# A change to a kernel

A Trainium2 kernel in raw Bass. Each change is traced through the code before it is run; then its result is given, and at the end why.

## The inputs

From the reference program:

~~~python
D_MODEL = 1024
BATCH = 1
SEQ = 256
DEPTH = 2
CTX_LEN = 256
GRID_W = 64
W_FOURIER = D_MODEL // 2
N_FOURIER_GROUPS = 4
W_SSM = D_MODEL // 2
SSM_GROUP = 16
N_SSM_GROUPS = W_SSM // SSM_GROUP
SSM_STATE = 64
DT_MIN = 1e-3
DT_MAX = 1e-1
D_FF = ((8 * D_MODEL // 3 + 255) // 256) * 256
N_EXPERTS = 8
TOP_K = 2
D_FF_EXPERT = 7 * D_MODEL // 2
N_DENSE = (DEPTH + 1) // 2
N_MOE = DEPTH // 2
OFF_SSM = W_FOURIER
OFF_GA = W_FOURIER + W_SSM
OFF_GB = OFF_GA + D_MODEL
IN_COLS = OFF_GB + D_MODEL
EPS = 1e-6
POS_BASE = 10000.0
kernel_name = 'fourier_s5_gated_moe_diffusion_block'
~~~

The reference program's inputs, by name, type and shape:

~~~text
x: float32 [1, 256, 1024]
c: float32 [1, 1024]
ctx: float32 [1, 256, 1024]
c_ctx: float32 [1024]
w_mod: float32 [2, 1024, 6144]
b_mod: float32 [2, 6144]
norm1_g: float32 [2, 1024]
norm2_g: float32 [2, 1024]
w_in: float32 [2, 1024, 3072]
w_four: float32 [2, 512, 1024]
ssm_a_re: float32 [2, 2, 32, 64]
ssm_a_im: float32 [2, 2, 32, 64]
ssm_log_dt: float32 [2, 2, 32]
ssm_b_re: float32 [2, 2, 32, 64, 16]
ssm_b_im: float32 [2, 2, 32, 64, 16]
ssm_c_re: float32 [2, 2, 32, 16, 64]
ssm_c_im: float32 [2, 2, 32, 16, 64]
ssm_d: float32 [2, 512]
w_glu_a: float32 [2, 512, 1024]
w_glu_b: float32 [2, 512, 1024]
w_out: float32 [2, 1024, 1024]
ffn_w_gate: float32 [1, 1024, 2816]
ffn_w_up: float32 [1, 1024, 2816]
ffn_w_down: float32 [1, 2816, 1024]
moe_w_router: float32 [1, 1024, 8]
moe_b_router: float32 [1, 8]
moe_w_gate: float32 [1, 8, 1024, 3584]
moe_w_up: float32 [1, 8, 1024, 3584]
moe_w_down: float32 [1, 8, 3584, 1024]
final_g: float32 [1024]
~~~

## The kernel

This version passes the check below. Parts that the changes do not touch are left out, as marked.

~~~python
from contextlib import ExitStack
import numpy as np
import concourse.bass as bass
from concourse import mybir
F32 = mybir.dt.float32
F32R = mybir.dt.float32r
I32 = mybir.dt.int32
U32 = mybir.dt.uint32
ALU = mybir.AluOpType
ACT = mybir.ActivationFunctionType
AX = mybir.AxisListType
P = 128
D = 1024
KD = D // P
CTX = 256
SEQ = 256
NT = CTX + SEQ
DEPTH = 2
# ... lines 19 to 26 left out
PARTS = (12, 10)
# ... lines 28 to 31 left out
RING = 3
# ... lines 33 to 37 left out
ADA_TILES = 12 * DEPTH
MOD_BATCH = (4, 8, 12, ADA_TILES)
FFN_MOD = 12
# ... lines 41 to 76 left out
def program(nc, a, out, bps, cks, gds, uds, yds):
    top = ExitStack()
    with top:
# ... lines 80 to 137 left out
        a_high = sem("a_high")
# ... lines 139 to 142 left out
        w_low = sem("w_low")
        hid_high = sem("hid_high")
        hid_low = sem("hid_low")
        a_ready = sem("a_ready")
        dense_done = sem("dense_done")
        side_done = sem("side_done")
        bank_free = [sem(f"bank_free{i}") for i in range(8)]
        scan_step = sem("scan_step")
        mix_ready = sem("mix_ready")
        out_ready = sem("out_ready")
        out_stored = sem("out_stored")
        dense_order, side_order, lag_at = [], [], {}
        bank_of = {}
        uses = [0] * 8
        def dense(keys, banks):
            for n, key in enumerate(keys):
                b = banks[n % len(banks)]
                bank_of[key] = (b, uses[b])
                uses[b] += 1
                dense_order.append(key)
        def side(keys):
            for n, key in enumerate(keys):
                b = 4 + n % 4
                bank_of[key] = (b, uses[b])
                uses[b] += 1
                if key[0] == "lag":
                    lag_at[key] = ITS * key[1] + 4 * key[2] + 3
                else:
# ... lines 171 to 177 stand in the diff
             + [("dft2", 0, m, s) for m in range(4) for s in range(2)])
        side([("lag", 0, mh) for mh in range(2)])
# ... lines 180 to 185 stand in the diff
                ffn_keys += [("gate", 0, m), ("up", 0, m)]
            ffn_keys += [("down" + str(part), 0, m) for m in range(8)]
        dense(ffn_keys, (0, 1, 4, 5))
        dense([("ss", 1, 0), ("inv", 1, 0)], (6, 7))
        dense(blocks_of(1, ("u", "f", "ga", "gb", "ya", "glub", "glua")), (0, 1, 2, 3))
        side([("dft1", 1, m, t) for m in range(4) for t in range(2, 4)])
        side([("E", 1, m, d) for m in range(4) for d in range(2)])
        side([("dft2", 1, m, 1) for m in range(4)])
        side([("Y", 1, mh, c) for mh in range(2) for c in range(2)])
        dense(blocks_of(1, ("out",)), range(8))
        dense([("ss", 1, 1), ("inv", 1, 1)], (2, 3))
        dense_at = {k: i for i, k in enumerate(dense_order)}
        side_at = {k: i for i, k in enumerate(side_order)}
        def place(key):
            b, n = bank_of[key]
            if key in dense_at:
                return ps[:, b, :], dense_done, bank_free[b], dense_at[key], n
            if key in lag_at:
                return ps[:, b, :], lags_done, bank_free[b], lag_at[key], n
            return ps[:, b, :], side_done, bank_free[b], side_at[key], n
        def bank_for(pe, key):
            bank, _, free, _, n = place(key)
            if n:
                pe.wait_ge(free, n)
            return bank
        def arrived(eng, key):
            bank, done, free, i, _ = place(key)
            eng.wait_ge(done, i + 1)
            return bank, free
        def taken(eng, key):
            _, _, free, _, n = place(key)
            eng.wait_ge(free, n + 1)
        ffn_tiles = []
        for part, size in enumerate(PARTS):
            first = part * PARTS[0] // 2
            ffn_tiles += [("ffn_gu", 0, n) for n in range(first, first + size // 2)]
            ffn_tiles += [("ffn_down" + str(part), 0, n) for n in range(4)]
        split_tiles = ffn_tiles + [("w_in", 1, 1), ("w_in", 1, 0)]
        out_tiles = [("w_out", 1, 0), ("w_out", 1, 1)]
        def mods(*ts):
            return [("mod", 0, t) for t in ts]
        stream = mods(0, 1, 2, 4) + [("w_in", 0, 2)] + mods(5) + [("w_in", 0, 3), ("pack", 0, 0)]
        stream += mods(6) + [("w_in", 0, 0)] + mods(7) + [("w_in", 0, 4)] + mods(8) + [("w_in", 0, 5)] + mods(9)
# ... lines 229 to 236 stand in the diff
        stream += [("w_glu_a", 1, 0), ("w_out", 1, 0), ("w_out", 1, 1)]
        moves = stream
        stream = [k for k in stream if k[0] not in ("pack", "toep", "ys")]
        stream_at = {k: i for i, k in enumerate(stream)}
        last_use = {}
        for l in range(DEPTH):
            last_use.update({("w_in", l, 1): ("u", l, 3), ("w_in", l, 0): ("f", l, 3),
                             ("w_in", l, 2): ("ga", l, 3), ("w_in", l, 3): ("ga", l, 7),
                             ("w_in", l, 4): ("gb", l, 3), ("w_in", l, 5): ("gb", l, 7),
                             ("w_four", l, 0): ("ya", l, 7), ("w_glu_b", l, 0): ("glub", l, 7),
                             ("w_glu_a", l, 0): ("glua", l, 7), ("w_out", l, 0): ("out", l, 3),
                             ("w_out", l, 1): ("out", l, 7)})
            last_use.update({("bp", l, h): ("E", l, 2 * h + 1, 1) for h in range(2)})
            last_use.update({("ck", l, mh): ("Y", l, mh, 1) for mh in range(2)})
            for n in range(FB // 2):
                last_use[("ffn_gu", l, n)] = ("up", l, 2 * n + 1)
            for n in range(4):
                for part in range(2):
                    last_use[("ffn_down" + str(part), l, n)] = ("down" + str(part), l, 2 * n + 1)
        moe_order = [("gate", 0), ("up", 0)]
        for c in range(1, FCH):
            moe_order += [("gate", c), ("up", c), ("down", c - 1)]
        moe_order += [("down", FCH - 1)]
# ... lines 260 to 274 left out
        aTl = sb(lows, "aTl", [P, KD, NT], F32R)
# ... lines 276 to 344 left out
        hid = sb(ffn_whole, "hid", [P, max(PARTS), NT])
        ffn_whole.close()
        ffn = ExitStack()
        hidl = sb(ffn, "hidl", [P, max(PARTS), NT], F32R)
        hidh = sb(ffn, "hidh", [P, max(PARTS), NT], F32R)
        FWH = [sb(ffn, f"FWH{i}", [P, SLOT], F32R) for i in range(2)]
        aTh = sb(ffn, "aTh", [P, KD, NT], F32R)
# ... lines 352 to 427 left out
        for i_ in range(NE // 2):
            first_pass += [(i_,) + m_ for m_ in misc_order
                           if (i_, m_[0], m_[1]) != (0, 0, "S") and not ((i_, m_[0]) == (NE // 2 - 1, 1) and m_[1] in "WG")]
# ... lines 431 to 456 left out
        def _(sp):
            sp.dma_start(silu_c[:], a["cT"]).then_inc(cond_in, 16)
            sp.dma_start(con[:, 0:C_FIRST], a["con"][:, 0:C_FIRST]).then_inc(con_in, 16)
            def ring_load(key):
# ... lines 461 to 477 left out
                if n >= RING:
                    before = stream[n - RING]
# ... lines 480 to 530 left out
            def expert(e, pas):
                x = e + NE * pas
                for t in range(MRING, TILES + MRING):
                    if pas == 0 and e == NE - 1 and t >= TILES:
                        continue
# ... lines 536 to 542 left out
            sp.wait_ge(dense_done, dense_at[("out", DEPTH - 1, 7)] + 1)
# ... lines 544 to 558 left out
        def _(act):
# ... lines 560 to 576 left out
            def mod_rows(t):
                if t % 4 < 3:
                    return
                act.wait_ge(mod_rows_done, t + 1)
                if t >= 4:
                    act.wait_ge(mod_cols_done, t // 4)
                nc.scalar.activation(mrow[:], ps[:, 2, :], ACT.Copy).then_inc(mod_rows_taken, 1)
# ... lines 584 to 622 left out
            def store_lags(l, mh):
                act.wait_ge(g_made, 2 * l + mh + 1)
                act.dma_start(gds[l, 2 * mh:2 * mh + 2].rearrange("m p c -> p m c"), Gss[mh][:]).then_inc(g_stored, 16)
# ... lines 626 to 648 left out
            mod_rows(0)
            mod_rows(1)
# ... lines 651 to 658 left out
            def weights_high(i):
                if i >= 2:
                    _, done, _, at, _ = place(last_use[split_tiles[i - 2]])
                    act.wait_ge(done, at + 1)
                n_ = stream_at[split_tiles[i]]
                act.wait_ge(landed[n_ % RING], 16 * (n_ // RING + 1))
                w_ = tile_src(split_tiles[i]).shape[-1]
                nc.scalar.activation(FWH[i % 2][:, 0:w_], ring[n_ % RING][:, 0:w_], ACT.Copy).then_inc(w_high, 1)
# ... lines 667 to 670 left out
            def hidden_high(m, m0):
                taken(act, ("up", 0, m))
                nc.scalar.activation(hidh[:, m - m0, :], hid[:, m - m0, :], ACT.Copy).then_inc(hid_high, 1)
            def shift(l, n_):
                lo = CTX if (l, n_) == (1, 1) else 0
                split = (l, n_) in ((0, 1), (1, 0))
                for kk in range(KD):
                    act.wait_ge(a_block, KD * (2 * l + n_) + kk + 1)
                    for s_ in range(lo // CTX, 2):
                        v = slice(256 * s_, 256 * s_ + 256)
                        last = nc.scalar.activation((aTh if split else aT)[:, kk, v], aT[:, kk, v], ACT.Identity,
                                                    bias=modv[:, l, 24 * n_ + kk, s_:s_ + 1])
                    last.then_inc(a_high if split else a_ready, 1)
                if (l, n_) == (1, 0):
# ... lines 685 to 687 left out
                    weights_high(len(split_tiles) - 1)
            for l in range(DEPTH):
                t0 = CTX * l
                n = NT - t0
                root("ss", l, 0)
                if l == 0:
                    mod_rows(2)
                    mod_rows(3)
                shift(l, 0)
                for m in range(4):
                    stage_u(l, m)
                    if l == 0 and m == 1:
                        mod_rows(4)
                if l == 0:
                    for k in range(4):
                        evac(("ga", l, k), G[:, k, t0:NT], ACT.Sigmoid, n)
                        turned(0, 2 * k)
                        turned(0, 2 * k + 1)
                        if k == 1:
                            mod_rows(5)
                    masked(0, 0)
                    masked(0, 1)
                    for k in range(4, 8):
                        evac(("ga", l, k), G[:, k, t0:NT], ACT.Sigmoid, n)
                        if k == 5:
                            mod_rows(6)
                for m in range(4):
                    evac(("f", l, m), uF[:, m, t0:NT], cols=n)
                    if l == 0 and m == 1:
                        mod_rows(7)
# ... lines 718 to 723 left out
                if l == 1:
                    for m in range(8):
                        evac(("ga", l, m), G[:, m, t0:NT], ACT.Sigmoid, n)
                if l == 0:
                    mod_rows(8)
                for m in range(8):
                    if l == 0 and m == 3:
                        store_lags(0, 0)
                    evac(("gb", l, m), G2[:, m, t0:NT], ACT.Sigmoid, n)
                    if l == 0 and m < 4:
                        for i in range(2 * m, 2 * m + 2):
                            store_reads(0, i)
                        for i in range(2 * m + 2, 2 * m + 4):
                            if i < ITS:
                                masked(0, i)
                    if l == 0 and m == 4:
                        store_lags(0, 1)
                        act.wait_ge(b_masked, 2 * ITS)
                        act.dma_start(raw[:].rearrange("p a r c h -> p (a r c h)"), a["bc"][1]).then_inc(raw_in, 16)
                    if l == 0 and m == 5:
                        mod_rows(9)
                stage_y(l, 0)
                stage_y(l, 1)
                if l == 0:
                    for m in range(8):
                        turned(1, m)
                    mod_rows(10)
                for m in range(8):
                    if l == 0 and m >= 4:
                        masked(1, m - 4)
                        store_reads(1, m - 4)
                    evac(("glub", l, m), aT[:, m, t0:NT], ACT.Sigmoid, n)
                if l == 1:
                    out_weights_high(0)
# ... lines 758 to 770 stand in the diff
                        nc.scalar.activation(Gh[:, m, :], G[:, m, CTX:NT], ACT.Copy).then_inc(mixed_high, 1)
                    taken(act, ("glua", 1, 7))
                    out_weights_high(1)
# ... lines 774 to 779 stand in the diff
                        for m in range(m0, m0 + size):
                            if m - m0 >= 2:
                                taken(act, ("up", l, m - 2))
                            evac(("gate", l, m), sg[:, m % 2, :], ACT.Silu)
                            if m > m0:
                                hidden_high(m - 1, m0)
                            if m % 2:
# ... lines 787 to 800 stand in the diff
                nc.scalar.activation(ftokh[:, g // 2, (g % 2) * 512:(g % 2) * 512 + 512], ps[:, FTOK_BANK[g], :],
                                     ACT.Copy).then_inc(ftok_high, 1)
            act.wait_ge(top_ready, 1)
            nc.scalar.activation(wt[:, :, 1:2], wt[:, :, 0:1], ACT.Exp).then_inc(weights_exp, 1)
            def split(t, buf, x, halves=(0, 1)):
                if t >= TILES:
                    t, x = t - TILES, x + 1
                act.wait_ge(mlanded[t % MRING], x * (16 * TILES // MRING) + 16 * (t // MRING + 1))
                for h in halves:
                    o = slice(HALF * h, HALF * h + HALF)
                    nc.scalar.activation(WH[buf][:, o], mring[t % MRING][:, o], ACT.Copy).then_inc(high_done, 1)
            def take_high(pas, i, what, dst, par=0):
                b, _, u = misc_use(pas, i, what, par)
                act.wait_ge(misc_done, u + 1)
                nc.scalar.activation(dst, ps[:, 6 + b, :], ACT.Copy).then_inc(misc_high, 1)
            def take_weights(pas, i, par, to):
                b, _, u = misc_use(pas, i, ("W", 0), par)
                act.wait_ge(misc_done, u + 1)
                nc.scalar.activation(wslot[:, to:to + 1], ps[:, 6 + b, SEQ:SEQ + 1], ACT.Copy)
                nc.scalar.activation(SelT[:, to, :], ps[:, 6 + b, 0:SEQ], ACT.Copy).then_inc(misc_taken[b], 1)
            def xg_high(g):
                return XGh[:, 2 * g:2 * g + 2, :].rearrange("p a c -> p (a c)")
            def begin(pas):
                for g in range(4):
# ... lines 825 to 828 left out
            def pair(pas, i):
                for par in range(2):
                    e = i * 2 + par
                    x = e + NE * pas
                    for t, (kind, c) in enumerate(moe_order):
                        act.wait_ge(tile_done, x * TILES + t + 1)
                        if kind == "gate":
# ... lines 836 to 841 left out
                        if (kind, c) == ("up", 5) and not at_end(pas, i, par):
                            take_weights(pas, i, par, 1 - par)
                        if (kind, c) == ("up", 6):
# ... lines 845 to 850 left out
                            continue
# ... lines 852 to 875 left out
        def _(dve):
# ... lines 877 to 1094 left out
            def invert(l, n_):
                taken(dve, ("ss", l, n_))
                rows = slice(ST if (l, n_) == (1, 1) else 0, P)
                V.reciprocal(rms[rows, 0:P], rms[rows, 0:P]).then_inc(inv_ready, 1)
            def norm(l, n_):
# ... lines 1100 to 1102 left out
                bank, free = arrived(dve, ("inv", l, n_))
# ... lines 1104 to 1111 left out
                if (l, n_) in ((0, 1), (1, 0)):
                    for kk in range(KD):
                        dve.wait_ge(a_high, KD * l + kk + 1)
                        if l:
                            dve.wait_ge(a_copied, kk + 1)
                        for s_ in range(2):
                            v = slice(256 * s_, 256 * s_ + 256)
                            last = V.scalar_tensor_tensor(aTl[:, kk, v], aT[:, kk, v],
                                                          modv[:, l, 24 * n_ + kk, s_:s_ + 1],
                                                          aTh[:, kk, v].bitcast(F32), ALU.add, ALU.subtract)
                        last.then_inc(a_ready, 1)
                    weights_low(len(split_tiles) - 1 if l else 1)
            def weights_low(i):
                s_, w_ = stream_at[split_tiles[i]] % RING, tile_src(split_tiles[i]).shape[-1]
                dve.wait_ge(w_high, i + 1)
                V.tensor_tensor(ringl[s_][:, 0:w_], ring[s_][:, 0:w_], FWH[i % 2][:, 0:w_].bitcast(F32),
                                ALU.subtract).then_inc(w_low, 1)
            def out_weights_low(i):
                s_ = stream_at[out_tiles[i]] % RING
                dve.wait_ge(w_high, len(split_tiles) + i + 1)
                V.tensor_tensor(ringl[s_][:], ring[s_][:], (OH0[:] if i == 0 else OHs[:, 1, :]).bitcast(F32),
                                ALU.subtract).then_inc(w_low, 1)
            def hidden_low(m, m0):
                dve.wait_ge(hid_high, m + 1)
                V.tensor_tensor(hidl[:, m - m0, :], hid[:, m - m0, :],
                                hidh[:, m - m0, :].bitcast(F32), ALU.subtract).then_inc(hid_low, 1)
            def residual(key, l, m, gate, lo, squares=True):
                bank, free = arrived(dve, key)
                for s_ in range(lo // CTX, 2):
                    v = hT[:, m, 256 * s_:256 * s_ + 256]
                    last = V.scalar_tensor_tensor(v, bank[:, 256 * s_ - lo:256 * s_ - lo + 256],
                                                  modv[:, l, gate + m, s_:s_ + 1], v, ALU.mult, ALU.add)
# ... lines 1144 to 1148 left out
            for l in range(DEPTH):
# ... lines 1150 to 1198 left out
                for m in range(8):
                    if l == 0:
                        in_powers(1, m)
                    taken(dve, ("ga", l, m))
                    bank, free = arrived(dve, ("ya", l, m))
# ... lines 1204 to 1207 left out
                for m in range(8):
                    taken(dve, ("glub", l, m))
                    taken(dve, ("gb", l, m))
                    bank, free = arrived(dve, ("glua", l, m))
                    V.tensor_tensor(aT[:, m, t0:NT], aT[:, m, t0:NT], bank[:, 0:n_], ALU.mult).then_inc(free, 1)
                    taken(dve, ("glua", l, m))
# ... lines 1214 to 1237 left out
                if l == 0:
# ... lines 1239 to 1241 left out
                    ahead = 2
                    for part, size in enumerate(PARTS):
                        m0 = part * PARTS[0]
                        for m in range(m0, m0 + size):
                            taken(dve, ("gate", l, m))
                            bank, free = arrived(dve, ("up", l, m))
# ... lines 1248 to 1250 left out
                            if m % 2:
                                if m == m0 + size - 1:
                                    hidden_low(m, m0)
                                weights_low(ahead)
                                ahead += 1
                        for m in range(8):
                            residual(("down" + str(part), l, m), l, m, 40, 0, part == 1)
                            if m % 2:
                                if ahead < len(split_tiles) - 1:
                                    weights_low(ahead)
                                ahead += 1
# ... lines 1262 to 1321 left out
            def scatter(pas, i, j, par=0):
                b, _, u = misc_use(pas, i, ("S", j), par)
                dve.wait_ge(misc_done, u + 1)
                for i_ in range(2):
                    v = hT[:, 2 * j + i_, CTX:NT]
                    last = V.scalar_tensor_tensor(v, ps[:, 6 + b, 256 * i_:256 * i_ + 256],
                                                  modv[:, 1, 40 + 2 * j + i_, 1:2], v, ALU.mult, ALU.add)
# ... lines 1329 to 1341 left out
            def pair(pas, i):
                for par in range(2):
# ... lines 1344 to 1346 left out
                    for t, (kind, c) in enumerate(moe_order):
                        if kind == "gate" and c >= 1:
                            take_low(pas, i, ("T", c - 1), ht(hTh, c - 1), ht(hTl, c - 1), par)
                        if (kind, c) == ("gate", 0) and not head:
                            for j in range(2):
                                scatter(pas, i, j, par)
                        if kind == "up":
# ... lines 1354 to 1359 left out
                        if (kind, c) == ("up", 0) and not head:
                            for j in range(2, 4):
                                scatter(pas, i, j, par)
                        if (kind, c) == ("up", 1) and par and not at_end(pas, i, par):
                            onehot(pas, e + 1)
                            token_weights(e + 1)
                        if (kind, c) == ("up", 6):
# ... lines 1367 to 1372 left out
                            continue
# ... lines 1374 to 1405 left out
        def _(pe):
            mm = nc.tensor.matmul
            def mod_sums(t):
                if t == 3:
                    pe.wait_ge(ahead_in[0], 16)
                    wv = GR[:, 0:SLOT].rearrange("p (k c) -> p k c", k=KD)
                else:
                    n = stream_at[("mod", 0, t)]
                    pe.wait_ge(landed[n % RING], 16 * (n // RING + 1))
                    wv = ring[n % RING][:].rearrange("p (k c) -> p k c", k=KD)
                if t and t % 4 == 0:
                    pe.wait_ge(mod_rows_taken, t // 4)
                for k in range(KD):
                    g = 32 * (k % 4)
                    last = mm(ps[g:g + 8, 2, :], silu4[:, k, t % 4, :], wv[:, k, :],
                              start=(t % 4 == 0 and k < 4), stop=(t % 4 == 3 and k >= 4), skip_group_check=True)
                last.then_inc(mod_rows_done, 1)
            def mod_turn(t):
                if t % 4 < 3:
                    return
                pe.wait_ge(mod_rows_taken, t // 4 + 1)
                if t - 3 in MOD_BATCH:
                    pe.wait_ge(mod_cols_taken, MOD_BATCH.index(t - 3) + 1)
                cols = ps[:, 3, 8 * t - 24:8 * t + 8].rearrange("p (t q c) -> p q t c", t=4, q=4)
                for q in range(4):
                    last = mm(cols[:, q], mrow[:, P * q:P * q + P],
                              con[:, C_SEL:C_SEL + 8].rearrange("p (t c) -> p t c", c=2), start=True, stop=True)
                last.then_inc(mod_cols_done, 1)
            def turn(l, n):
                b = n % 2 if l == 0 else 0
                pe.wait_ge(powers_made, ITS * l + n + 1)
                for r in range(2):
                    bank = bank_for(pe, ("turn", l, n, r))
# ... lines 1439 to 1441 left out
            def lags(l, n):
                b = n % 2
                mh, q = n // 4, n % 4
                pe.wait_ge(c_made, ITS * l + n + 1)
                pe.wait_ge(b_masked, 2 * (ITS * l + n + 1))
                bank = bank_for(pe, ("lag", l, mh)) if q == 0 else place(("lag", l, mh))[0]
                o = GW * (q // 2) + (SG * (CHUNK - 1) if q % 2 else 0)
                s_ = 0 if q % 2 else SG
                for r in range(2):
                    for g in range(4):
                        rows = slice(32 * g, 32 * g + 32)
                        last = mm(bank[rows, o:o + P], LBs[b][:, g, r, :], CWs[b][:, r, g, s_:s_ + P],
                                  start=(q == 0 and r == 0), stop=(q == 3 and r == 1), skip_group_check=True)
                last.then_inc(lags_done, 1)
            pe.wait_ge(silu_c_ready, 1)
            pe.wait_ge(mod_bank_zero, 1)
            def slot(key):
                n = stream_at[key]
                pe.wait_ge(landed[n % RING], 16 * (n // RING + 1))
                return ring[n % RING]
            def product(key, pairs, cols=NT, blocks=None):
                bank = bank_for(pe, key)
                for k, (w, x) in enumerate(pairs):
                    if blocks:
# ... lines 1466 to 1480 stand in the diff
                    last = mm(bank, wl[:, k, :], xh[:, k, :], start=False, stop=(k == n - 1))
                last.then_inc(place(key)[1], 1)
            def sums(l, n):
                g0 = 2 if (l, n) == (1, 1) else 0
                bank = bank_for(pe, ("ss", l, n))
                for k in range(KD):
                    pe.wait_ge(sq_ready, KD * (2 * l + n) + k + 1)
                    for g in range(g0, 4):
                        last = mm(bank[32 * g:32 * g + 32, 0:P], ones[:, 0:32], aT[:, k, P * g:P * g + P],
                                  start=(k == 0), stop=(k == KD - 1))
                last.then_inc(dense_done, 1)
            def inverse_rows(l, n):
                g0 = 2 if (l, n) == (1, 1) else 0
                rows = slice(32 * g0, P)
                bank = bank_for(pe, ("inv", l, n))
                pe.wait_ge(inv_ready, 2 * l + n + 1)
                for g in range(g0, 4):
# ... lines 1498 to 1509 stand in the diff
                banks = [bank_for(pe, ("out", 1, m)) for m in range(8)]
                highs = [v.rearrange("p (k c) -> p k c", k=KD) for v in (OH0[:], OHs[:, 1, :])]
                lows_ = [ringl[stream_at[out_tiles[h]] % RING][:].rearrange("p (k c) -> p k c", k=KD) for h in range(2)]
                for h in range(2):
                    pe.wait_ge(w_high, len(split_tiles) + h + 1)
                    for k in range(KD):
                        pe.wait_ge(mixed_high, k + 1)
                        for m in range(4):
                            mm(banks[4 * h + m][:, 0:SEQ], highs[h][:, k, P * m:P * m + P], Gh[:, k, :],
                               start=(k == 0), stop=False)
                for h in range(2):
                    pe.wait_ge(w_low, len(split_tiles) + h + 1)
                    for m in range(4):
                        for k in range(KD):
                            mm(banks[4 * h + m][:, 0:SEQ], lows_[h][:, k, P * m:P * m + P], Gh[:, k, :],
                               start=False, stop=False)
                        for k in range(KD):
                            pe.wait_ge(mixed_rest, k + 1)
                            last = mm(banks[4 * h + m][:, 0:SEQ], highs[h][:, k, P * m:P * m + P], Gl[:, k, CTX:NT],
                                      start=False, stop=(k == KD - 1))
                        last.then_inc(dense_done, 1)
            def split_inputs():
                for name, i in (("u", len(ffn_tiles)), ("f", len(ffn_tiles) + 1)):
                    t0 = CTX if name == "f" else 0
                    pe.wait_ge(w_high, i + 1)
                    wh = FWH[i % 2][:].rearrange("p (k c) -> p k c", k=KD)
                    wl = ringl[stream_at[split_tiles[i]] % RING][:].rearrange("p (k c) -> p k c", k=KD)
                    banks = [bank_for(pe, (name, 1, m)) for m in range(4)]
                    for k in range(KD):
                        pe.wait_ge(a_high, KD + k + 1)
                        for m in range(4):
                            mm(banks[m][:, 0:NT - t0], wh[:, k, P * m:P * m + P], aTh[:, k, t0:NT],
                               start=(k == 0), stop=False)
                    if name == "u":
                        pe.wait_ge(w_low, i + 1)
                        for m in range(4):
                            for k in range(KD):
                                mm(banks[m][:, 0:NT - t0], wl[:, k, P * m:P * m + P], aTh[:, k, t0:NT],
                                   start=False, stop=False)
                        for m in range(4):
                            for k in range(KD):
                                pe.wait_ge(a_ready, 2 * KD + k + 1)
                                last = mm(banks[m][:, 0:NT - t0], wh[:, k, P * m:P * m + P], aTl[:, k, t0:NT],
                                          start=False, stop=(k == KD - 1))
                            last.then_inc(dense_done, 1)
                    else:
                        for m in range(4):
                            for k in range(KD):
                                mm(banks[m][:, 0:NT - t0], wh[:, k, P * m:P * m + P], aTl[:, k, t0:NT],
                                   start=False, stop=False)
                        pe.wait_ge(w_low, i + 1)
                        for m in range(4):
                            for k in range(KD):
                                last = mm(banks[m][:, 0:NT - t0], wl[:, k, P * m:P * m + P], aTh[:, k, t0:NT],
                                          start=False, stop=(k == KD - 1))
                            last.then_inc(dense_done, 1)
            for l in range(DEPTH):
# ... lines 1567 to 1576 left out
                for m in range(4 if l == 0 else 0):
                    product(("u", l, m), [(w[:, k, P * m:P * m + P], aT[:, k, :]) for k in range(KD)],
                            blocks=(a_ready, 0) if m == 0 else None)
                    if l == 0 and m == 1:
                        mod_sums(4)
                def gate_a(k):
                    w = slot(("w_in", l, 2 + k // 4))[:].rearrange("p (k c) -> p k c", k=KD)
                    product(("ga", l, k), [(w[:, q, P * (k % 4):P * (k % 4) + P], aT[:, q, t0:NT]) for q in range(KD)], n_)
                if l == 0:
                    mod_turn(4)
                    for k in range(4):
# ... lines 1588 to 1590 left out
                        if k == 1:
                            mod_sums(5)
                        if k == 2:
                            mod_turn(5)
                def fourier_in():
                    wf = slot(("w_in", l, 0))[:].rearrange("p (k c) -> p k c", k=KD)
                    for m in range(4):
                        product(("f", l, m), [(wf[:, k, P * m:P * m + P], aT[:, k, t0:NT]) for k in range(KD)], n_)
                        if l == 0 and m == 1:
                            mod_sums(7)
# ... lines 1601 to 1613 left out
                for m in range(4):
# ... lines 1615 to 1617 left out
                    for d in range(2):
                        bank = bank_for(pe, ("E", l, m, d))
                        for g in range(4):
                            for r in range(2):
                                o = (2 * g + r) * NCH
                                for c in range(2):
# ... lines 1624 to 1629 left out
                                    last = mm(o_, w[:, d, g, r, rows], u_, start=True, stop=True)
                        last.then_inc(side_done, 1)
                if l == 0:
                    for k in range(4, 8):
                        gate_a(k)
                        if k == 5:
                            mod_sums(6)
                    mod_turn(6)
                    fourier_in()
                    mod_turn(7)
# ... lines 1640 to 1650 left out
                if l == 0:
                    mod_sums(8)
                if l:
                    pe.wait_ge(a_copied, KD)
                for name, tile in ((("gb", 4),) if l == 0 else (("ga", 2), ("gb", 4))):
                    for h in range(2):
                        w = slot(("w_in", l, tile + h))[:].rearrange("p (k c) -> p k c", k=KD)
                        for m in range(4):
                            product((name, l, 4 * h + m),
                                    [(w[:, k, P * m:P * m + P], aT2[:, k, :] if l else aT[:, k, :]) for k in range(KD)], n_)
                            if l == 0 and h == 0:
                                if m == 0:
                                    mod_turn(8)
                                lags(0, 2 * m)
                                lags(0, 2 * m + 1)
                            if l == 0 and (h, m) == (1, 1):
                                mod_sums(9)
                        if l == 0 and h == 1:
                            mod_turn(9)
                n = NCH - HALF_C * l
                for mh in range(2):
                    w = slot(("ck", l, mh))[:].rearrange("p (m d r g c) -> p m d r g c", m=2, d=2, r=2, g=4)
                    banks = [bank_for(pe, ("Y", l, mh, c)) for c in range(2)]
                    if mh == 0:
                        pe.wait_ge(scan_step, 4 * NCH * (l + 1))
                    for i in range(8):
                        m, g = 2 * mh + i // 4, i % 4
                        for d in range(2):
                            for r in range(2):
                                for c in range(2):
                                    rows = slice(ST * c, ST * c + ST)
                                    o_ = banks[c][:, NCH * i:NCH * i + NCH]
# ... lines 1683 to 1686 left out
                                    mm(o_, w[rows, i // 4, d, r, g, :], h_, start=((i, d, r) == (0, 0, 0)),
# ... lines 1688 to 1690 left out
                    for i in range(8):
                        m, g = 2 * mh + i // 4, i % 4
                        for c in range(2):
                            q = 8 * m + 2 * g + c
                            last = mm(banks[c][:, NCH * i:NCH * i + NCH], R3[:, P * q:P * q + P],
# ... lines 1696 to 1701 left out
                for m in range(8):
                    product(("ya", l, m), [(w[:, k, P * m:P * m + P], uF[:, k, t0:NT]) for k in range(MB)], n_)
                    if l == 0:
                        turn(1, m)
                if l == 0:
                    mod_sums(10)
                for name in ("glub", "glua"):
                    w = slot(("w_" + name[:3] + "_" + name[3], l, 0))[:].rearrange("p (k c) -> p k c", k=MB)
                    pe.wait_ge(ys_in, 16 * 2 * (l + 1))
                    for m in range(8):
                        product((name, l, m), [(w[:, k, P * m:P * m + P], pack[:, k, 0:CHUNK * n]) for k in range(MB)], n_)
                        if l == 0 and name == "glub" and m >= 4:
                            lags(1, m - 4)
                        if l == 0 and name == "glub" and m == 0:
                            mod_turn(10)
                    if l == 0 and name == "glub":
                        mod_sums(11)
                if l == 0:
                    mod_turn(11)
                if l:
                    split_outputs()
                for h in range(2 if l == 0 else 0):
                    w = slot(("w_out", l, h))[:].rearrange("p (k c) -> p k c", k=KD)
                    for m in range(4):
                        product(("out", l, 4 * h + m),
                                [(w[:, k, P * m:P * m + P], G[:, k, t0:NT]) for k in range(KD)], n_,
                                blocks=(mix_ready, 8 * l) if h + m == 0 else None)
# ... lines 1729 to 1734 stand in the diff
                        pe.wait_ge(w_high, i_ + 1)
                        part = int(name[-1]) if name[-1] in "01" else None
                        w_ = tile_src(ffn_tiles[i_]).shape[-1]
# ... lines 1738 to 1748 stand in the diff
                            wh, wl = (v.rearrange("p (k c) -> p k c", k=PARTS[part])
# ... lines 1750 to 1761 stand in the diff
                    last = mm(ps[:, 7 - t, 0:NE], aT[:, k, CTX + P * t:CTX + P * t + P], wrt[:, k, :],
                              start=(k == 0), stop=(k == KD - 1))
                if k == KD - 1:
                    last.then_inc(logits_done, 1)
                for t in range(2):
                    last = nc.tensor.transpose(ps[:, FTOK_BANK[2 * t + k // 4], P * (k % 4):P * (k % 4) + P],
                                               aT[:, k, CTX + P * t:CTX + P * t + P], ident)
                    if k % 4 == 3:
                        last.then_inc(ftok_done, 1)
            pe.wait_ge(sel_ready, 1)
            tri = con[:, C_TRI:C_TRI + P]
            mm(ps[:, 7, 16:24], tri, sel[:, 0, :], start=True, stop=True)
            mm(ps[:, 7, 24:32], ones, sel[:, 0, :], start=True, stop=False)
            mm(ps[:, 7, 24:32], tri, sel[:, 1, :], start=False, stop=True)
            mm(ps[:, 7, 32:40], ones, sel[:, 0, :], start=True, stop=False)
            mm(ps[:, 7, 32:40], ones, sel[:, 1, :], start=False, stop=True).then_inc(rank_done, 1)
            pe.wait_ge(ftok_low, 4)
            def misc(pas, i, what, par=0):
                b, n, _ = misc_use(pas, i, what, par)
                if not (pas == 0 and i == "before" and what in (("G", 0), ("G", 1))):
                    pe.wait_ge(misc_taken[b], n)
                return ps[:, 6 + b, :]
            def gather(pas, i, g, par=0):
                bank = misc(pas, i, ("G", g), par)
                for k in range(2):
                    o = P * (2 * g + k)
                    for n, (f, t) in enumerate(((ftokh, 0), (ftokl, 0), (ftokh, 1), (ftokl, 1))):
                        last = mm(bank[:, 2 * P * k:2 * P * k + 2 * P], f[:, t, o:o + P], S[:, t, :],
                                  start=(n == 0), stop=(n == 3))
                last.then_inc(misc_done, 1)
            def turn_weights(pas, i, par, of):
# ... lines 1793 to 1795 left out
                for t in range(2):
                    last = mm(bank[:, SEQ:SEQ + 1], S[:, t, P * of:P * of + P].bitcast(F32), wtok[:, t, of:of + 1],
# ... lines 1798 to 1805 left out
            def scatter(pas, i, j, par, of):
                bank = misc(pas, i, ("S", j), par)
                for i_ in range(2):
                    m = 2 * j + i_
                    for y, part in enumerate((yeh, yel)):
                        last = mm(bank[:, 256 * i_:256 * i_ + 256], part[:, P * m:P * m + P], SelT[:, of, :],
# ... lines 1812 to 1823 left out
            def pair(pas, i):
                for par in range(2):
# ... lines 1826 to 1828 left out
                    for t, (kind, c) in enumerate(moe_order):
# ... lines 1830 to 1837 left out
                        else:
                            outs = [(ps[:, 2 * (c % 2) + (kind == "up"), :],
                                     [((XGh[:, k, P * par:P * par + P], XGl[:, k, P * par:P * par + P]), 512 * k)
                                      for k in range(KD)], True, True)]
                            if kind == "gate" and c >= 2:
                                pe.wait_ge(hid_ready, x * FCH + c - 1)
                        seen = 0
                        for out_, pairs, first, final in outs:
                            for q, ((ah, al), o) in enumerate(pairs):
# ... lines 1847 to 1850 left out
                                mm(out_, ah, WH[buf][:, o:o + 512], start=(first and q == 0), stop=False)
                                mm(out_, al, WH[buf][:, o:o + 512], start=False, stop=False)
# ... lines 1853 to 1858 left out
                        for out_, pairs, first, final in outs:
                            for q, ((ah, al), o) in enumerate(pairs):
# ... lines 1861 to 1864 left out
                                last = mm(out_, ah, WL[buf][:, o:o + 512], start=False,
                                          stop=(final and q == len(pairs) - 1))
                        last.then_inc(tile_done, 1)
                        if kind == "gate":
# ... lines 1869 to 1875 left out
                        if (kind, c) == ("up", 0) and not head:
                            for j in range(2, 4):
                                scatter(pas, i, j, par, 1 - par)
                        if (kind, c) == ("up", 5) and not at_end(pas, i, par):
# ... lines 1880 to 1882 left out
                        if (kind, c) == ("up", 6):
# ... lines 1884 to 1900 left out
            for j in range(4):
                for i_ in range(2):
                    m = 2 * j + i_
                    for y, part in enumerate((yeh, yel)):
                        last = mm(ps[:, j, 256 * i_:256 * i_ + 256], part[:, P * m:P * m + P], SelT[:, 1, :],
                                  start=(y == 0), stop=(y == 1))
                last.then_inc(last_done, 1)
            for k in range(KD):
                pe.wait_ge(last_squared, k + 1)
                for g in range(2):
                    last = mm(ps[32 * g:32 * g + 32, 4, 0:P], ones[:, 0:32], fin[:, k, P * g:P * g + P],
# ... lines 1912 to 1914 left out
            for g in range(2):
                last = mm(ps[:, 5, P * g:P * g + P], ident[0:ST, 32 * g:32 * g + 1].to_broadcast([ST, P]),
                          rms[0:ST, 0:P], start=True, stop=True)
            last.then_inc(last_spread, 1)
def layout(x, c, ctx, c_ctx, w_mod, b_mod, norm1_g, norm2_g, w_in, w_four, ssm_a_re, ssm_a_im, ssm_log_dt,
# ... lines 1920 to 1935 left out
    r["w_mod"] = cut(w_mod, D, 512).reshape(ADA_TILES, P, SLOT)
# ... lines 1937 to 1956 left out
    r["ffn_down0"] = cut(ffn_w_down[0, :PARTS[0] * P], PARTS[0] * P, 256)
    r["ffn_down1"] = cut(ffn_w_down[0, PARTS[0] * P:], PARTS[1] * P, 256)
# ... lines 1959 to 1982 left out
~~~

## The check

Each version is built for the chip and then run in the instruction-level simulator with its race detector on. The run must end, and the outputs must be finite and agree with the reference within bounds. A version can fail by a data race, a semaphore race, a deadlock, NaN or inf, wrong values, a read of memory that it has not written, or a refusal by the build. The simulator fills memory that was never written with NaN and refuses most reads of bytes that still belong to an earlier tile.

## Change 1, to the kernel above

~~~diff
--- before.py
+++ after.py
@@ -171,7 +171,7 @@
                     side_order.append(key)
         def blocks_of(l, names):
             return [(n, l, m) for n in names for m in range(4 if n in ("u", "f") else 8)]
-        dense([("ss", 0, 0), ("inv", 0, 0)] + blocks_of(0, ("u", "ga", "f", "gb", "ya", "glub", "glua", "out")) + [("ss", 0, 1), ("inv", 0, 1)], (0, 1))
+        dense([("ss", 0, 0), ("inv", 0, 0)] + blocks_of(0, ("u", "ga", "f", "gb", "ya", "glub", "glua", "out")), (0, 1))
         side([("turn", 0, n, r) for n in range(ITS) for r in range(2)])
         side([("E", 0, m, d) for m in range(4) for d in range(2)])
         side([("dft1", 0, m, t) for m in range(4) for t in range(4)]
@@ -180,6 +180,7 @@
         side([("Y", 0, mh, c) for mh in range(2) for c in range(2)])
         side([("turn", 1, n, r) for n in range(ITS) for r in range(2)])
         side([("lag", 1, mh) for mh in range(2)])
+        dense([("ss", 0, 1), ("inv", 0, 1)], (6, 7))
         ffn_keys = []
         for part, size in enumerate(PARTS):
             for m in range(part * PARTS[0], part * PARTS[0] + size):
@@ -229,8 +230,9 @@
         stream += [("ck", 0, 0), ("toep", 0, 0), ("ck", 0, 1), ("w_four", 0, 0)] + mods(10)
         stream += [("ys", 0, 0), ("ys", 0, 1), ("w_glu_b", 0, 0)] + mods(11) + [("w_glu_a", 0, 0)]
         stream += [("w_out", 0, 0), ("w_out", 0, 1)]
+        stream += mods(FFN_MOD)
         for i, key in enumerate(ffn_tiles):
-            stream += [key] + (mods(FFN_MOD + i - 1) if 0 < i <= ADA_TILES - FFN_MOD else [])
+            stream += [key] + (mods(FFN_MOD + i) if 0 < i < ADA_TILES - FFN_MOD else [])
         stream += [("w_in", 1, 1), ("w_in", 1, 0), ("bp", 1, 0), ("pack", 1, 0), ("bp", 1, 1)]
         stream += [("w_in", 1, n) for n in (2, 3, 4, 5)]
         stream += [("toep", 1, 0), ("ck", 1, 0), ("ck", 1, 1), ("w_four", 1, 0), ("w_glu_b", 1, 0), ("ys", 1, 0), ("ys", 1, 1)]
@@ -758,13 +760,12 @@
                 if l == 0:
                     mod_rows(11)
                     act.wait_ge(mix_ready, 8)
-                    weights_high(0)
                     for k in range(4, 8):
                         masked(1, k)
                         store_reads(1, k)
-                    for mh in range(2):
-                        store_lags(1, mh)
-                    weights_high(1)
+                    store_lags(1, 0)
+                    weights_high(0)
+                    store_lags(1, 1)
                 if l == 1:
                     for m in range(8):
                         act.wait_ge(mix_ready, 8 + m + 1)
@@ -774,6 +775,7 @@
                 root("ss", l, 1)
                 shift(l, 1)
                 if l == 0:
+                    weights_high(1)
                     ahead = 2
                     for part, size in enumerate(PARTS):
                         m0 = part * PARTS[0]
@@ -787,14 +789,14 @@
                                 if m == m0 + size - 1:
                                     hidden_high(m, m0)
                                 weights_high(ahead)
-                                if 3 <= ahead < ADA_TILES - FFN_MOD + 3:
-                                    mod_rows(FFN_MOD + ahead - 3)
+                                if 3 <= ahead < ADA_TILES - FFN_MOD + 2:
+                                    mod_rows(FFN_MOD + ahead - 2)
                                 ahead += 1
                         for t in range(4):
                             if ahead < len(split_tiles) - 1:
                                 weights_high(ahead)
-                            if 3 <= ahead < ADA_TILES - FFN_MOD + 3:
-                                mod_rows(FFN_MOD + ahead - 3)
+                            if 3 <= ahead < ADA_TILES - FFN_MOD + 2:
+                                mod_rows(FFN_MOD + ahead - 2)
                             ahead += 1
             for n_, g in enumerate((0, 2, 1, 3)):
                 act.wait_ge(ftok_done, n_ + 1)
@@ -1466,15 +1468,27 @@
                         pe.wait_ge(blocks[0], blocks[1] + k + 1)
                     last = mm(bank[:, 0:cols], w, x, start=(k == 0), stop=(k == len(pairs) - 1))
                 last.then_inc(place(key)[1], 1)
-            def split_product(key, wh, wl, xh, xl, n, blocks, tile):
+            def first_gates(wh, wl):
+                parts = [(m, u) for m in range(2) for u in range(2)]
+                banks = [bank_for(pe, (("gate", "up")[u], 0, m)) for m, u in parts]
+                for k in range(KD):
+                    pe.wait_ge(a_high, k + 1)
+                    for bank, (m, u) in zip(banks, parts):
+                        mm(bank, wh[:, u, k, P * m:P * m + P], aTh[:, k, :], start=(k == 0), stop=False)
+                pe.wait_ge(w_low, 1)
+                for bank, (m, u) in zip(banks, parts):
+                    for k in range(KD):
+                        mm(bank, wl[:, u, k, P * m:P * m + P], aTh[:, k, :], start=False, stop=False)
+                for bank, (m, u) in zip(banks, parts):
+                    for k in range(KD):
+                        pe.wait_ge(a_ready, KD + k + 1)
+                        last = mm(bank, wh[:, u, k, P * m:P * m + P], aTl[:, k, :], start=False, stop=(k == KD - 1))
+                    last.then_inc(dense_done, 1)
+            def split_product(key, wh, wl, xh, xl, n, tile):
                 bank = bank_for(pe, key)
                 for k in range(n):
-                    if blocks:
-                        pe.wait_ge(a_high, k + 1)
                     mm(bank, wh[:, k, :], xh[:, k, :], start=(k == 0), stop=False)
                 for k in range(n):
-                    if blocks:
-                        pe.wait_ge(blocks[0], blocks[1] + k + 1)
                     mm(bank, wh[:, k, :], xl[:, k, :], start=False, stop=False)
                 pe.wait_ge(w_low, tile)
                 for k in range(n):
@@ -1498,12 +1512,11 @@
                     last = mm(bank[:, P * g:P * g + P], ident[rows, 32 * g:32 * g + 1].to_broadcast([P - 32 * g0, P]),
                               rms[rows, 0:P], start=True, stop=True)
                 last.then_inc(dense_done, 1)
-            for t in range(2):
+            for t in range(3):
                 mod_sums(t)
             pe.wait_ge(con_in, 16)
             sums(0, 0)
-            for t in range(2, 4):
-                mod_sums(t)
+            mod_sums(3)
             mod_turn(3)
             inverse_rows(0, 0)
             def split_outputs():
@@ -1729,6 +1742,8 @@
                         if l == 0 and 1 <= 4 * h + m <= 4:
                             lags(1, 3 + 4 * h + m)
                 sums(l, 1)
+                if l == 0:
+                    mod_sums(FFN_MOD)
                 inverse_rows(l, 1)
                 if l == 0:
                     for i_, (name, _, t) in enumerate(ffn_tiles):
@@ -1738,11 +1753,13 @@
                         low = ringl[stream_at[ffn_tiles[i_]] % RING][:, 0:w_]
                         if part is None:
                             wh, wl = (v.rearrange("p (u k c) -> p u k c", u=2, k=KD) for v in (FWH[i_ % 2][:], low))
+                            if i_ == 0:
+                                first_gates(wh, wl)
+                                continue
                             for m in range(2):
                                 for u, n_u in enumerate(("gate", "up")):
                                     split_product((n_u, l, 2 * t + m), wh[:, u, :, P * m:P * m + P],
-                                                  wl[:, u, :, P * m:P * m + P], aTh, aTl, KD,
-                                                  (a_ready, KD) if i_ + m + u == 0 else None, i_ + 1)
+                                                  wl[:, u, :, P * m:P * m + P], aTh, aTl, KD, i_ + 1)
                         else:
                             if t == 0:
                                 pe.wait_ge(hid_low, sum(PARTS[:part + 1]))
@@ -1750,12 +1767,11 @@
                                       for v in (FWH[i_ % 2][:, 0:w_], low))
                             for m in range(2):
                                 split_product((name[4:], l, 2 * t + m), wh[:, :, P * m:P * m + P],
-                                              wl[:, :, P * m:P * m + P], hidh, hidl, PARTS[part],
-                                              None, i_ + 1)
-                        if 1 < i_ <= ADA_TILES - FFN_MOD + 1:
-                            mod_turn(FFN_MOD + i_ - 2)
+                                              wl[:, :, P * m:P * m + P], hidh, hidl, PARTS[part], i_ + 1)
                         if 0 < i_ <= ADA_TILES - FFN_MOD:
-                            mod_sums(FFN_MOD + i_ - 1)
+                            mod_turn(FFN_MOD + i_ - 1)
+                        if 0 < i_ < ADA_TILES - FFN_MOD:
+                            mod_sums(FFN_MOD + i_)
             for k in range(KD):
                 pe.wait_ge(a_ready, (2 * DEPTH - 1) * KD + k + 1)
                 for t in range(2):
~~~

### Trace

1. The diff, in order:
   - `("ss",0,1)` and `("inv",0,1)` move from banks 0/1 to 6/7, registered after the side lags.
   - The stream puts mod 12 before the first FFN tile. Mods 13 to 23 follow tiles 1 to 11.
   - ACT: `weights_high(0)` goes between `store_lags(1, 0)` and `store_lags(1, 1)`; `weights_high(1)` goes after `shift(0,1)`; `mod_rows` indices shift.
   - PE: `first_gates` takes four banks at once for tile 0; `split_product` loses its per-block waits.
   - PE: `mod_sums(2)` moves before `sums(0, 0)`; `mod_sums(12)` goes between `sums(0,1)` and `inverse_rows`; FFN mod calls shift.

2. Banks. `dense_order` keeps its order: out, ss, inv, gate, so `dense_done` thresholds keep their meaning. The sixteen `turn(1,n,r)` keys cycle over 4 to 7, and lags 1 take 4 and 5. Bank 6 therefore passes from its last turn key to ss(0,1), and bank 7 likewise to inv. `bank_for` waits `bank_free[b]` for `uses[b]`, which includes every earlier owner. ACT has issued `turned(1,m)` for all m before this point. The later owner ss(1,0) in bank 6 counts one more use, which `root` releases and `invert` already waits for through `taken`. FFN keys remain on 0, 1, 4, 5. No bank conflict follows.

3. Stream and ring. Let w_out(0,0) be N. Then w_out(0,1)=N+1, mod12=N+2, ffn0=N+3, ffn1=N+4, mod13=N+5, ffn2=N+6, mod14=N+7; for 1<=i<=11, ffn_i=N+2+2i and mod(12+i)=N+3+2i. Near the end ffn11=N+24, mod23=N+25, ffn12=N+26, ffn13=N+27. Twelve mods appear in both versions, so positions after the mods agree again. RING is 3: ffn0 waits for out(0,3), ffn1 for out(0,7), mod12 for glua 7, and ffn2 for up(0,1).

4. Could `ringl` be overwritten while PE reads it? ffn0 and ffn2 now share a slot (N+3, N+6). `weights_low(2)` waits `w_high` 3, and `weights_high(2)` first waits for the last use of `split_tiles[0]`, up 1. Middle: ffn5=N+12, whose nearest equal slot is ffn2=N+6. Last: ffn13=N+27 shares with ffn11=N+24, guarded by the same i-2 wait. FWH parity has that guard too. The question closes.

5. `weights_high(0)` now needs out(0,3). Does PE need ACT on the way there? Out 1 to 3 carry `lags(1, 4..6)`, which need `b_masked`; `masked(1,4..7)` stand earlier on ACT. `store_lags(1,0)` needs lags(1,0..3), issued beside glub. Out results are drained by DVE's `residual`. The printed ACT order gives no cycle. `store_lags(1,1)` needs lag 7, issued at out 4, and out 4 does not need ACT's FFN work.

6. Where DVE calls `weights_low(0)` is left out. A call before the out residuals would stop the drain, because `w_high` 1 now depends on out 3. For layer 0, only tile 1 is printed in `norm`. The hidden place decides this, and no printed line shows it too early.

7. `weights_high(1)` waits for ffn1 landed, so out 7 done; it stands after `root` and `shift(0,1)`. DVE's `weights_low(1)` comes at the end of `norm(0,1)`, after its `a_high` waits, which `shift` supplies without needing `w_low`. Of the weight counts, PE's first tile needs only `w_high` 1 and `w_low` 1, beside `a_high`, `a_ready` and its banks. Nothing waits backwards.

8. `first_gates`: banks 0, 1, 4, 5 for gate0, up0, gate1, up1, equal to registration order. Each bank is a whole 512-column output. Each group has one `start` at k=0 and one stop at k=7 of the last sweep. The Trainium skill's PSUM page states that `first_mm` clears bits only within the output's bank and written quadrants, so four open groups in four banks do not disturb one another. The three sweeps are high*high, low*high, high*low: the same terms as before. The `a_high` waits run 1 to 8, `a_ready` 9 to 16. `dense_done` rises four times in registered order. The `wh` view `p u k c` has 2*8*256 columns, so each slice is P by P. The wait on `w_low` 1 guards `wl`. Later products of tile 0 do not exist because of `continue`; tiles 1 onward find all of aTh and aTl complete by PE order, which replaces the removed waits.

9. Could holding four banks hang? Banks 0/1 come back from out residuals; banks 4/5 from lag(1,0) and lag(1,1), whose last product is `lags(1,7)` at out 4. DVE drains those independently of gates.

10. `mod_sums(12)`: slot N+2, then `mod_rows_taken` 3, given by `mod_rows(11)` earlier on ACT. Bank 2 is used by nobody else until layer 1. Its start at t%4==0 covers all quadrants with k<4. mod13 reuses its slot after `mod_rows_done` 13 under the ring scheme; mod12's sums precede the gates, so SP gets past N+5.

11. FFN mod counts. ACT: ahead 3..13 gives t 13..23. PE: turns 12..23 at i 1..12, sums 13..23 at i 1..11. First batch: `mod_sums(15)` after tile 3; ACT at m=7, ahead=5, takes tile 5, needing N+12, whose predecessor N+9 is mod15, then takes rows 15; PE turns 15 after tile 4. Middle: sums 19 after tile 7, rows at ahead 9, turn after tile 8. Last: sums 23 after tile 11; rows at ahead 13 (m=15); tile 13 at N+27 needs ffn11 done; turn 23 after tile 12. ACT never needs a tile beyond the sums awaited. `mod_rows(12)` disappears, but it returns at once for t%4<3.

12. `mod_sums(2)` early: stream position 2 is among the first three loads, with no reuse wait. It writes bank 2, while ss(0,0) is in bank 0. The accumulation order 0,1,2,3 is unchanged.

13. Semaphore races: each reload of a ring slot still follows the consumer of the previous load, so the `landed` waits at exact multiples of 16 stay ordered. `w_high` and `w_low` keep one writer engine each, in tile order.

14. Weighed: the riskiest new dependency is `weights_high(0)` on ffn0 behind out(0,3), closed by `masked(1,k)` standing before it on printed lines and by DVE draining the outs. The riskiest access is the shared `ringl` slot of ffn0 and ffn2, closed by the i-2 wait. The residue is the unseen DVE position of `weights_low(0)`. The forecast is a pass.

Verdict before the run: it passes the check (chance of passing: 77 in 100).

### Result

The version passed the check.

## Why change 1 passed

A near version deadlocked:

~~~text
DeadlockException: Deadlock detected!
simulate(): machine quiescent with 9 timeline(s) still parked — deadlock:
  Core 0: SP waits for PE, PE waits for ACT, ACT waits for SP.
  The program has branches, so an instruction said to be still to come may never run.
  Core 0: SP is stuck at I-159 (DMACopy, kernel.py:488): dense_done (Sem151) is 52 and must be >= 54. PE I-8002 (Matmult, kernel.py:1469) would add 1, but comes 16 instructions after I-7985, where PE is stuck; 127 more instructions would add to it.
[cut]
~~~

From that version to this one:

~~~diff
--- before.py
+++ after.py
@@ -761,10 +761,10 @@
                     mod_rows(11)
                     act.wait_ge(mix_ready, 8)
-                    weights_high(0)
                     for k in range(4, 8):
                         masked(1, k)
                         store_reads(1, k)
-                    for mh in range(2):
-                        store_lags(1, mh)
+                    store_lags(1, 0)
+                    weights_high(0)
+                    store_lags(1, 1)
                 if l == 1:
                     for m in range(8):
~~~

The place most easily broken is ACT's first FFN tile copy. `weights_high(0)` waits for `ffn_gu` 0 to land. Its ring slot is three places after `w_out` 0, so SP must first see `out` 3 done. By the code's `dense` order, two layer-0 keys (`ss`, `inv`) and 48 further blocks precede `out` 0, so `out` 3 makes `dense_done` 54.

PE reaches `out` 3 only through `lags(1, 3 + 4 * h + m)`, called after `out` 1 to 4. `lags(1, 4)` waits for `b_masked`, which ACT's `masked(1, k)` for k from 4 must feed. This version has the `for k in range(4, 8)` loop with `masked(1, k)` ahead of `weights_high(0)`, so the ring wait cannot stop the masks.

The near version put `weights_high(0)` before that loop. Its message shows exactly this circle: "SP waits for PE, PE waits for ACT, ACT waits for SP", with `dense_done` at 52 and 54 needed. 52 is `out` 0 and 1 done, so PE likely stood in `lags(1, 4)`; the message does not name that wait. `store_lags(1, 0)` may also stand before the copy, since lags 0 to 3 are issued beside `glub`. The rule comes from the code's waits and in-order queues; the message confirms the cycle.

The trace in hindsight. Step 5 decided it: it tied `weights_high(0)` to out 3 and found `masked(1,4..7)` ahead of it. Step 4 has two slips. The first is "whose nearest equal slot is ffn2=N+6". The nearest equal ring slot to N+12 is N+9, mod 15, as step 11 says; ffn2 is only the nearest FFN tile there. Step 4 also says that ffn0 and ffn2 "now share a slot"; the sharing is not new, since the old stream had them at N+2 and N+5, also three apart. Steps 5, 6, 9, 10 and 13 lean on left-out lines: the DVE drains, the place of `weights_low(0)`, and the ring loader's waits. The pass settles step 6's doubt in the simulator: that place caused no deadlock. Chip behaviour: not run.

To carry over. When a ring order or an early weight copy changes, follow the copy's landing wait back to the last use of the slot's earlier tile, and check that every producer PE needs from the copying engine before that use is issued ahead of the copy on that engine's queue.
